# A change to a kernel

A Trainium2 kernel in Tile. Each change is traced through the code before it is run; then its result is given, and at the end why.

## The inputs

From the reference program:

~~~python
D_MODEL = 1024
BATCH = 1
SEQ = 256
DEPTH = 2
N_MIXERS = 2
HEAD_DIM = 64
FOX_HEADS = D_MODEL // HEAD_DIM
DIL_HEADS = D_MODEL // HEAD_DIM
DIL_CONFIGS = ((128, 1), (512, 4), (2048, 16))
N_DIL_GROUPS = len(DIL_CONFIGS)
ROPE_THETA = 500000.0
ROPE_DIM = HEAD_DIM // 4
D_FF = 2816
Q_BLOCK = 128
EPS = 1e-6
MACARON_WEIGHT = 0.5
N_SUBLAYERS = 3
N_FOX_LAYERS = (DEPTH + 1) // 2
N_DIL_LAYERS = DEPTH // 2
FOX_IN = 3 * FOX_HEADS * HEAD_DIM + FOX_HEADS
DIL_IN = N_DIL_GROUPS * 3 * DIL_HEADS * HEAD_DIM
kernel_name = "hybrid_fox_dilated_macaron_adaln"
_drawn_inputs = setup_inputs
def setup_inputs(seed: int = 0) -> dict:
    key = jax.random.key(seed)
    ks = jax.random.split(key, 20)
    D = D_MODEL
    nrm = jax.random.normal
    x = nrm(ks[0], (BATCH, SEQ, D), jnp.float32)
    c = nrm(ks[1], (BATCH, D), jnp.float32)
    offs = jax.random.randint(ks[2], (BATCH, 1), 0, 4096, dtype=jnp.int32)
    positions = (offs + jnp.arange(SEQ, dtype=jnp.int32)[None, :]).astype(jnp.int32)
    mod_w = nrm(ks[3], (DEPTH, D, N_SUBLAYERS * 3 * D), jnp.float32) * (0.5 * D ** -0.5)
    mod_b = nrm(ks[4], (DEPTH, N_SUBLAYERS * 3 * D), jnp.float32) * 0.01
    norm_g = 1.0 + 0.02 * nrm(ks[5], (DEPTH, N_SUBLAYERS, D), jnp.float32)
    ffn_w_gate = nrm(ks[6], (DEPTH, 2, D, D_FF), jnp.float32) * D ** -0.5
    ffn_w_up = nrm(ks[7], (DEPTH, 2, D, D_FF), jnp.float32) * D ** -0.5
    ffn_w_down = nrm(ks[8], (DEPTH, 2, D_FF, D), jnp.float32) * D_FF ** -0.5
    fox_w_in = nrm(ks[9], (N_FOX_LAYERS, D, FOX_IN), jnp.float32) * D ** -0.5
    fox_b_f = jax.random.uniform(ks[10], (N_FOX_LAYERS, FOX_HEADS), jnp.float32, 1.0, 6.0)
    fox_q_g = 1.0 + 0.02 * nrm(ks[11], (N_FOX_LAYERS, HEAD_DIM), jnp.float32)
    fox_k_g = 1.0 + 0.02 * nrm(ks[12], (N_FOX_LAYERS, HEAD_DIM), jnp.float32)
    fox_w_out = nrm(ks[13], (N_FOX_LAYERS, FOX_HEADS * HEAD_DIM, D), jnp.float32) * (FOX_HEADS * HEAD_DIM) ** -0.5
    dil_w_in = nrm(ks[14], (N_DIL_LAYERS, D, DIL_IN), jnp.float32) * D ** -0.5
    dil_q_g = 1.0 + 0.02 * nrm(ks[15], (N_DIL_LAYERS, N_DIL_GROUPS, HEAD_DIM), jnp.float32)
    dil_k_g = 1.0 + 0.02 * nrm(ks[16], (N_DIL_LAYERS, N_DIL_GROUPS, HEAD_DIM), jnp.float32)
    dil_w_out = nrm(ks[17], (N_DIL_LAYERS, DIL_HEADS * HEAD_DIM, D), jnp.float32) * (DIL_HEADS * HEAD_DIM) ** -0.5
    return {"x": x, "c": c, "positions": positions, "mod_w": mod_w, "mod_b": mod_b,
            "norm_g": norm_g, "ffn_w_gate": ffn_w_gate, "ffn_w_up": ffn_w_up,
            "ffn_w_down": ffn_w_down, "fox_w_in": fox_w_in, "fox_b_f": fox_b_f,
            "fox_q_g": fox_q_g, "fox_k_g": fox_k_g, "fox_w_out": fox_w_out,
            "dil_w_in": dil_w_in, "dil_q_g": dil_q_g, "dil_k_g": dil_k_g, "dil_w_out": dil_w_out}
def setup_inputs(seed=0):
    import zlib
    import numpy as np
    out = dict(_drawn_inputs(seed))
    spreads = {}
    factors = {'mod_b': 5.295,
     'norm_g': 8.0,
     'fox_q_g': 8.0,
     'fox_k_g': 8.0,
     'dil_q_g': 8.0,
     'dil_k_g': 8.0}
    for name, (base, spread) in spreads.items():
        noise = np.random.default_rng([zlib.crc32(name.encode()), seed]).standard_normal(out[name].shape)
        drawn = base * np.exp(spread * noise) if base else spread * noise
        out[name] = __import__('jax').numpy.asarray(drawn.astype(out[name].dtype))
    for name, factor in factors.items():
        out[name] = (out[name] * factor).astype(out[name].dtype)
    return out
~~~

## The kernel

This version passes the check below. Parts that the changes do not touch are left out, as marked.

~~~python
import heapq
from collections import deque
from contextlib import ExitStack
import concourse.bass as bass
import concourse.tile as tile
from concourse import mybir
from concourse._compat import with_exitstack
F32 = mybir.dt.float32
F32R = mybir.dt.float32r
I32 = mybir.dt.int32
BF16 = mybir.dt.bfloat16
AF = mybir.ActivationFunctionType
OP = mybir.AluOpType
AX = mybir.AxisListType
P = 128
D = 1024
S = 256
NT = S // P
KT = D // P
DFF = 2816
NF = DFF // P
H = 16
HD = 64
HG = 4
ROPE = 8
lo8, hi8 = slice(0, ROPE), slice(ROPE, 2 * ROPE)
OPEN_PE = 0
OPEN_GROUPS = (2, 2, 2, 2)
OPEN_HEAD = 4
OPEN_HOLD = 2
LO_BUFS = 2
T_FOX = 3
T_DIL = 3
PV_FOX = 2
PV_DIL = 2
FOX_FIRST = (6, 7, 7, 7)
FOX_PV = (0, 0, 14, 0)
CUM_DELAY = 8
FOX_ORDER = (("v", 0), ("qk", 0), ("qk", 1), ("v", 1), ("qk", 2), ("qk", 3), ("v", 2), ("v", 3))
DIL_FIRST = 8
DIL_PV = 14
WBUFS = 7
LAG = 4
FIRST = 4
TURN1 = 3
PUMP_FFN = 50
PUMP_FOX = 32
PUMP_DIL = 70
MOD_DELAY = 4
ACT_DELAY = 3
NORM_FOX = 5
NORM_DIL = 6
RAWS = 4
AHEAD = 6
MAN = 0
RI_DELAY = 1
SLACK = 50000.0
AT_LEAST = 2
BEHIND = 2
SLIP = 1000.0
REL = 1
QUIET0 = 5
QUIET1 = 0
QUIETM = 8
HEAD_GAP = 2
MODS_A = ((0, 0, 2), (0, 1, 0), (0, 1, 1))
MODS_FOX = ((0, 1, 2), (0, 2, 0), (0, 2, 1))
MODS_B = ((0, 2, 2), (1, 0, 0), (1, 0, 1))
MODS_B2 = ((1, 0, 2), (1, 1, 0), (1, 1, 1))
MODS_DIL = ((1, 1, 2), (1, 2, 0), (1, 2, 1))
MODS_C = ((1, 2, 2),)
NG = H // HG
CUM = P
GW = HG * HD
DIL = ((128, 1), (512, 4), (2048, 16))
ND = len(DIL)
EPS = 1e-6
NEG = -1.0e30
BIG = 3.0e38
MAGIC = 12582912.0
INV_FREQ = ("0x1.0000000000000p+0", "0x1.8d275e0000000p-3", "0x1.3411900000000p-5", "0x1.ddee9c0000000p-8",
            "0x1.72ba440000000p-10", "0x1.1f91f00000000p-12", "0x1.be21880000000p-15", "0x1.5a0f4e0000000p-17")
INV_2PI = (0.1591796875, -2.4743378162384033e-05, -1.0300027497578412e-09)
TWO_PI = 6.283185307179586
PI_IN = 3.1415925
@with_exitstack
def trunk_kernel(ctx, tc, x_in, c_in, positions, mod_w, mod_b, norm_g, w_gate, w_up, w_down,
                 fox_w_in, fox_b_f, fox_q_g, fox_k_g, fox_w_out,
                 dil_w_in, dil_q_g, dil_k_g, dil_w_out, out, n_sub=6):
    nc = tc.nc
    const = ctx.enter_context(tc.tile_pool(name="const", bufs=1))
    main = ctx.enter_context(tc.tile_pool(name="main", bufs=1))
    rawp = ctx.enter_context(tc.tile_pool(name="raw", bufs=1))
    wp = ctx.enter_context(tc.tile_pool(name="wp", bufs=WBUFS))
    dp = ctx.enter_context(tc.tile_pool(name="dp", bufs=1, space=bass.MemoryType.DRAM))
    ps = ctx.enter_context(tc.tile_pool(name="ps", bufs=1, space=bass.MemoryType.PSUM))
    engines = mybir.EngineType
    ctx.enter_context(tc.manual_schedule(engines={engines.PE, engines.SP}))
    def in_order(on=True):
        return tc.manual_schedule(engines={engines.DVE, engines.Activation, engines.Pool}) if on else ExitStack()
    clock = {"pe": 0.0, "dve": 0.0, "act": 0.0}
    def size(ap):
        n = 1
        for d in ap.shape[1:]:
            n *= d
        return n
    def pe_cost(name, out, ins):
        if name == "transpose":
            return size(out) * 0.86
        return size(out) / 2.4 * (4 if ins[0].dtype == F32 else 1) + 5
    class Timed:
        def __init__(self, key, engine, cost):
            self.key, self.engine, self.cost = key, engine, cost
        def __getattr__(self, name):
            fn = getattr(self.engine, name)
            def run(*args, **kw):
                out = args[0] if args else kw["out"]
                if self.key != "pe":
                    clock[self.key] = max(clock[self.key], clock["pe"] - SLIP)
                clock[self.key] += self.cost(name, out, args[1:])
                return fn(*args, **kw)
            return run
    pe = Timed("pe", nc.tensor, pe_cost)
    dve = Timed("dve", nc.vector, lambda name, out, ins: size(out) * 1.045 + 65)
    act = Timed("act", nc.scalar, lambda name, out, ins: size(out) * 0.92 + 30)
    def late(key):
        return clock[key] > clock["pe"] + SLACK
    def bank():
        return ps.tile([P, 512], F32, tag="bank", bufs=8, name="bank")
    def bank4():
        return ps.tile([P, 4, P], F32, tag="bank", bufs=8, name="bank4")
    now = [0]
    events = []
    def at(delay, fn, mod=False):
        heapq.heappush(events, (now[0] + delay, seq(), fn, mod))
    seq_n = [0]
    def seq():
        seq_n[0] += 1
        return seq_n[0]
    def tick():
        now[0] += 1
        weights.advance()
        while events and events[0][0] <= now[0]:
            heapq.heappop(events)[2]()
    def spread_out(delay, steps):
        def run():
            try:
                next(steps)
                at(2, run)
            except StopIteration:
                pass
        at(delay, run)
    def dram(t, off, ap):
        return bass.AP(tensor=t.tensor, offset=t.offset + off, ap=ap)
    ident = const.tile([P, P], F32, name="ident")
# ... lines 156 to 158 left out
    ones = const.tile([P, P], F32R, name="ones")
    nc.gpsimd.memset(ones.bitcast(F32), 1.0)
    mhalf = const.tile([P, 8], F32, name="mhalf")
    nc.gpsimd.memset(mhalf, -0.5)
    x = []
    for t in range(NT):
        x.append(main.tile([P, D], F32, tag=f"x{t}", name=f"x{t}"))
    hTh = [main.tile([P, KT, P], F32R, name=f"hTh{t}") for t in range(NT)]
    hTl = [main.tile([P, KT, P], F32R, name=f"hTl{t}") for t in range(NT)]
    ccols = const.tile([P, 1, KT], F32, name="ccols")
    gbcol = const.tile([P, 3, KT], F32, name="gbcol")
    ccol, (g00, shift_b, scale_b) = ccols[:, 0, :], (gbcol[:, i, :] for i in range(3))
    quiet = [0, 0]
    class Weights:
        def __init__(self):
            self.plan, self.raws, self.parts, self.stamps = [], [], [], []
            self.loaded = self.hi = self.lo = self.used = self.live = 0
            self.started = False
        def load(self):
            if self.loaded < len(self.plan):
                shape, loads = self.plan[self.loaded]
                raw = rawp.tile([P] + shape, F32, tag="raw", bufs=RAWS, name="raw")
                for view, src in loads(raw):
                    nc.sync.dma_start(view, src)
                self.raws.append(raw)
                self.loaded += 1
        def start(self):
            self.started = True
            for _ in range(RAWS):
                self.load()
        def split_hi(self):
            shape = self.plan[self.hi][0]
            wh = wp.tile([P] + shape, F32R, tag="wh", name="wh")
            wl = wp.tile([P] + shape, F32R, tag="wl", name="wl")
            act.copy(wh, self.raws[self.hi])
            self.parts.append((wh, wl))
            self.stamps.append(now[0])
            self.hi += 1
            self.live += 1
        def split_lo(self):
            wh, wl = self.parts[self.lo]
            dve.tensor_sub(wl, self.raws[self.lo], wh.bitcast(F32))
            self.lo += 1
            self.load()
        def advance(self):
            if self.started and now[0] >= quiet[0]:
                if self.lo < self.hi and self.stamps[self.lo] < now[0] and (
                        self.lo < self.used + AT_LEAST or not late("dve")):
                    self.split_lo()
                if self.hi < min(self.used + AHEAD, self.loaded) and self.live < WBUFS and (
                        self.hi < self.used + AT_LEAST + 1 or not late("act")):
                    self.split_hi()
        def need(self):
            self.used += 1
            while self.lo < self.used:
                if self.hi == self.lo:
                    self.split_hi()
                self.split_lo()
            return self.parts[self.used - 1]
        def release(self):
            def run():
                self.live -= 1
            at(REL, run)
    weights = Weights()
    mods = {}
    class Mods:
        def __init__(self, order):
            self.steps = [(v, k) for v in order for k in range(KT)]
            self.loaded, self.done, self.open = 0, 0, 0
            self.raws, self.biases, self.dst = deque(), deque(), {}
        def start(self):
            z = main.tile([P, D], F32, name="bias")
            nc.gpsimd.memset(z, 0.0)
            self.bias_tile = z
            self.bias(0)
            self.load()
            self.load()
        def bias(self, step):
            if step < len(self.steps):
                l, s, j = self.steps[step][0]
                col = (s * 3 + j) * D
                nc.sync.dma_start(self.bias_tile[0:1, :], mod_b[l:l + 1, col:col + D])
        def load(self):
            if self.loaded < len(self.steps):
                (l, s, j), k = self.steps[self.loaded]
                col = (s * 3 + j) * D
                raw = rawp.tile([P, D], F32, tag="mraw", bufs=2, name="mraw")
                nc.sync.dma_start(raw, mod_w[l, k * P:(k + 1) * P, col:col + D])
                self.raws.append(raw)
                self.loaded += 1
        def run(self):
            v, k = self.steps[self.done]
            l, s, j = v
            if k == 0:
                assert not self.open
                self.open += 1
                self.acc = main.tile([P, D], F32, tag="acc", bufs=1, name="acc")
            acc, raw = self.acc, self.raws.popleft()
            dve.scalar_tensor_tensor(acc, raw, ccol[:, k:k + 1], self.bias_tile if k == 0 else acc,
                                           op0=OP.mult, op1=OP.add)
            self.done += 1
            self.load()
            if k == 0:
                self.bias(self.done - 1 + KT)
            elif k == 2:
                dst = main.tile([P, D], F32, tag=f"mod{j}", name=f"mod{j}")
# ... lines 265 to 269 left out
        def finish(self, v, acc):
            def hi():
                if weights.live >= WBUFS:
                    return at(1, hi)
                ah = wp.tile([P, D], F32R, tag="wh", name="wh")
                al = wp.tile([P, D], F32R, tag="wl", name="wl")
                weights.live += 1
                act.copy(ah, acc)
                at(1, lambda: lo(ah, al))
            def lo(ah, al):
                dve.tensor_sub(al, acc, ah.bitcast(F32))
                for h in range(2):
                    sl = slice(h * 512, (h + 1) * 512)
                    at(MOD_DELAY, lambda sl=sl, h=h: spread(sl, ah[:, sl], al[:, sl], h))
            def spread(sl, ah, al, h):
# ... lines 285 to 288 left out
                if v[2] == 1:
                    dve.scalar_tensor_tensor(dst[:, sl], bp, 1.0, dst[:, sl], op0=OP.add, op1=OP.mult)
                elif v[2] == 2 and v[1] != 1:
                    act.activation(dst[:, sl], bp, AF.Copy, scale=0.5)
# ... lines 293 to 299 left out
        def __init__(self, vectors, units):
            self.n, self.units, self.done, self.seen = len(vectors) * KT, units, 0, 0
        def __call__(self):
            self.seen += 1
            self.go(min(self.n, -(-self.n * self.seen // self.units)))
        def go(self, want, force=False):
            if self.done < want and now[0] >= quiet[1] and (
                    force or self.done < want - BEHIND or not late("dve")):
                if vectors.open and vectors.steps[vectors.done][1] == 0:
                    return
                vectors.run()
                self.done += 1
        def flush(self):
            while self.done < self.n or vectors.open:
                self.go(self.n, True)
                tick()
    vectors = Mods(MODS_A + MODS_FOX + MODS_B + MODS_B2 + MODS_DIL + MODS_C)
    def mm3(o, ah, al, wh, wl, first, last):
        pe.matmul(o, ah, wh, start=first, stop=False)
        pe.matmul(o, ah, wl, start=False, stop=False)
        pe.matmul(o, al, wh, start=False, stop=last)
    def square(t, h, ss):
        junk = main.tile([P, 512], BF16, tag="junk", bufs=2, name="junk")
        act.activation(junk, x[t][:, h * 512:(h + 1) * 512], AF.Square, scale=1.0 / 32.0,
                             accum_out=ss[:, h:h + 1])
    def rms_scale(ss):
        ms = main.tile([P, 1], F32, tag="msq", bufs=4, name="msq")
        dve.scalar_tensor_tensor(ms, ss[:, 0:1], EPS, ss[:, 1:2], op0=OP.add, op1=OP.add)
        rs = main.tile([P, 1], F32, tag="rs", bufs=4, name="rs")
        nc.gpsimd.tensor_tensor(rs, ms, mhalf[:, 0:1], op=OP.pow)
        return rs
    class Boundary:
        def __init__(self, t, ys, l, s):
            self.t, self.ys, self.gate = t, ys, mods[l, s, 2]
            self.next = (l, s + 1) if s < 2 else (l + 1, 0)
            self.last = self.next[0] * 3 + self.next[1] >= n_sub
            self.ss = main.tile([P, 2], F32, tag="ss", bufs=4, name="ss")
            self.g, self.u = {}, {}
        def half(self, h):
            return slice(h * 512, (h + 1) * 512)
        def gated(self, h):
            self.g[h] = main.tile([P, 512], F32, tag="gy", bufs=2, name="gy")
            dve.tensor_mul(self.g[h], self.ys[h], self.gate[:, self.half(h)])
        def add(self, h):
            t, sl = self.t, self.half(h)
            dve.tensor_add(x[t][:, sl], x[t][:, sl], self.g[h])
            if self.last:
                dst = out[0].rearrange("(j r) d -> r j d", r=NT)[t] if n_sub > 3 else out[0, t * P:(t + 1) * P, :]
                nc.sync.dma_start(dst[:, sl], x[t][:, sl])
            else:
                square(t, h, self.ss)
        def gain(self, h):
            if not self.last:
                self.u[h] = main.tile([P, 512], F32, tag="u", bufs=3, name="u")
                dve.tensor_mul(self.u[h], x[self.t][:, self.half(h)], mods[self.next + (1,)][:, self.half(h)])
        def root(self):
            if not self.last:
                self.rs = rms_scale(self.ss)
        def scale(self, h):
            if not self.last:
                dve.scalar_tensor_tensor(self.u[h], self.u[h], self.rs, mods[self.next + (0,)][:, self.half(h)],
                                               op0=OP.mult, op1=OP.add)
        def turn(self, h, low=True):
            if self.last:
                return
            t, tp, ks = self.t, bank4(), slice(h * 4, (h + 1) * 4)
            for k in range(4):
                pe.transpose(tp[:, k, :], self.u[h][:, k * P:(k + 1) * P], ident)
            act.copy(hTh[t][:, ks, :], tp)
            self.low = lambda: dve.tensor_sub(hTl[t][:, ks, :], tp, hTh[t][:, ks, :].bitcast(F32))
            if low:
                self.low()
    def two_tiles(n, n_first, products, pump):
        ready = []
        def run(i, t):
            products(i, ready[i], t)
            tick()
        def both(i):
            run(i, 1)
            weights.release()
# ... lines 380 to 388 left out
    def plan_out(n_k, src):
        for k in range(n_k):
            weights.plan.append(([D], lambda raw, k=k: [(raw, src[k * P:(k + 1) * P, :])]))
    def out_phase(n_k, ah, al, l, s, pump, ready=None):
        ys = [[bank() for _ in range(2)] for _ in range(NT)]
        def products(k, w, t, halves=(0, 1)):
            while ready is not None and (k, t) not in ready:
                tick()
            for h in halves:
                sl = slice(h * 512, (h + 1) * 512)
                mm3(ys[t][h], ah(t, k), al(t, k), w[0][:, sl], w[1][:, sl], k == 0, k == n_k - 1)
# ... lines 400 to 403 left out
        def last_units(t, h):
            for i in range(LAG):
                if len(ws) <= i:
                    ws.append(weights.need())
                products(n_k - LAG + i, ws[i], t, (h,))
                if t == 1 and h == 1:
                    weights.release()
                if i % 2:
                    tick()
        last_units(0, 0)
        b0.gated(0)
        b0.add(0)
        b0.gain(0)
        last_units(0, 1)
        quiet[0] = now[0] + QUIET0
        b0.gated(1)
        b0.add(1)
        b0.gain(1)
        b0.root()
# ... lines 423 to 426 left out
        at(2, lambda: b1.gated(0))
        at(3, lambda: b1.add(0))
        at(3, lambda: b0.last or b0.low())
        last_units(1, 0)
        last_units(1, 1)
        quiet[0:2] = now[0] + QUIET1, now[0] + QUIETM
        b1.gated(1)
        b1.add(1)
        b1.gain(0)
        b1.root()
# ... lines 437 to 442 left out
    def plan_ffn(l, i, opened):
        wg, wu = w_gate[l, i], w_up[l, i]
        def rows(src, u, c0, n):
            return src[2 * u * P:(2 * u + 2) * P, c0:c0 + n].rearrange("(k p) n -> p k n", p=P)
        for c, (c0, src) in enumerate((c0, src) for c0 in range(0, 2560, 512) for src in (wg, wu)):
            if c >= opened:
                for u in range(KT // 2):
                    weights.plan.append(([2, 512], lambda raw, u=u, c0=c0, src=src: [(raw, rows(src, u, c0, 512))]))
        for u in range(KT // 2):
            weights.plan.append(([2, 512], lambda raw, u=u: [(raw[:, :, 0:256], rows(wg, u, 2560, 256)),
                                                             (raw[:, :, 256:512], rows(wu, u, 2560, 256))]))
        plan_out(NF, w_down[l, i])
    def ffn(l, i, s, pool, n_first, new_mods, permute=False, opening=None):
        pump = Pump(new_mods, PUMP_FFN)
        aTh = pool.tile([P, NT, NF, P], F32R, tag="aTh", name="aTh")
        aTl = pool.tile([P, NT, NF, P], F32R, tag="aTl", name="aTl")
        def proj(lead=0):
            o = [bank() for _ in range(NT)]
            def products(u, w, t):
                for kk in range(2):
                    k = 2 * u + kk
                    mm3(o[t], hTh[t][:, k, :], hTl[t][:, k, :], w[0][:, kk, :], w[1][:, kk, :], k == 0, k == KT - 1)
            two_tiles(KT // 2, lead, products, pump)
            return o
        def silu(gp, n):
            sg = pool.tile([P, 512], F32, tag="sg", bufs=4, name="sg")
            act.activation(sg[:, 0:n], gp, AF.Silu)
            return sg
        def evacuate(dh, dl, src):
            act.copy(dh, src)
            dve.tensor_sub(dl, src, dh.bitcast(F32))
# ... lines 474 to 509 left out
    def open_trunk(wg, wu, pool):
        c8 = pool.tile([KT, P], F32, name="c8")
        gb8 = pool.tile([3 * KT, P], F32, name="gb8")
        warm = pool.tile([P, 8], F32, name="warm")
# ... lines 514 to 521 left out
        def columns(rows, n, cols):
            cps = bank()
            pe.transpose(cps[:, 0:n * KT], rows, ident[0:n * KT, 0:n * KT])
            dve.tensor_copy(cols.rearrange("p a k -> p (a k)"), cps[:, 0:n * KT])
        columns(c8, 1, ccols)
        xT = pool.tile([P, NT, KT, P], F32, name="xT")
# ... lines 528 to 534 left out
        def normalize(t):
            ss = main.tile([P, 2], F32, tag="ss", bufs=4, name="ss")
# ... lines 537 to 539 left out
            def half(h):
                xn = main.tile([P, 512], F32, tag="u", bufs=3, name="u")
                dve.tensor_scalar(xn, x[t][:, h * 512:(h + 1) * 512], rs, None, op0=OP.mult)
                tp = bank4()
                for k in range(4):
                    pe.transpose(tp[:, k, :], xn[:, k * P:(k + 1) * P], ident)
                act.copy(xT[:, t, h * 4:(h + 1) * 4, :], tp)
            return [lambda: half(0), lambda: half(1)]
        def load_mod(q, rows):
            k0, n = groups[q]
            for k in range(rows.start, rows.stop, 2):
                raw = pool.tile([P, 2, 2, 2 * P], F32, tag="oraw", bufs=8, name="oraw")
                for i in range(2):
                    one = raw[:, i, :, 0:n * P]
                    nc.sync.dma_start(one, dram(mod_w, (k + i) * P * 9 * D + k0 * P, [[9 * D, P], [D, 2], [1, n * P]]))
                    raws[q, k + i] = one
        def load_weights(q):
            k0, n = groups[q]
            for k in range(k0, k0 + n):
                rows = slice(k * P, (k + 1) * P)
                raw = rawp.tile([P, 2, 512], F32, tag="raw", bufs=RAWS, name="raw")
                nc.sync.dma_start(raw[:, 0], wg[rows, 0:512])
                nc.sync.dma_start(raw[:, 1], wu[rows, 0:512])
                ws[0, k] = raw
                if k % 2 == 0:
                    raw = rawp.tile([P, 2, 512], F32, tag="raw", bufs=RAWS, name="raw")
                    nc.sync.dma_start(raw, wg[k * P:(k + 2) * P, 512:1024].rearrange("(k p) n -> p k n", p=P))
                    ws[1, k] = raw
        def split(key):
            raw = ws[key]
            wh = wp.tile([P, 2, 512], F32R, tag="wh", name="wh")
            wl = wp.tile([P, 2, 512], F32R, tag="wl", name="wl")
            act.copy(wh, raw)
            dve.tensor_sub(wl, raw, wh.bitcast(F32))
            ws[key] = wh, wl
            uses[key] = NT * (1 + key[0])
            weights.live += 1
        accs = {}
        def reduce(q, rows, extra=()):
            n = groups[q][1]
            for k in rows:
                if k < 2:
                    accs[q, k] = pool.tile([P, 2, 2 * P], F32, tag=f"cacc{k}", bufs=2, name=f"cacc{k}")[:, :, 0:n * P]
                    dve.tensor_scalar(accs[q, k], raws[q, k], ccol[:, k:k + 1], None, op0=OP.mult)
                else:
                    dve.scalar_tensor_tensor(accs[q, k % 2], raws[q, k], ccol[:, k:k + 1], accs[q, k % 2],
                                                   op0=OP.mult, op1=OP.add)
                if extra:
                    extra.pop(0)()
        def modulate(q, between):
# ... lines 590 to 600 left out
            sb = pool.tile([P, 2, 2], F32, tag="sb", bufs=4, name="sb")
            dve.scalar_tensor_tensor(sb[:, 1, 0:n], cp[:, n:2 * n], 1.0, scale_b[:, ks], op0=OP.add, op1=OP.add)
            dve.tensor_mul(sb[:, 1, 0:n], sb[:, 1, 0:n], g00[:, ks])
            dve.tensor_add(sb[:, 0, 0:n], cp[:, 0:n], shift_b[:, ks])
            hk = pool.tile([P, NT, 2, P], F32, tag="hk", bufs=2, name="hk")
            for i in range(n):
                dve.tensor_scalar(hk[:, :, i, :], xT[:, :, k0 + i], sb[:, 1, i:i + 1], sb[:, 0, i:i + 1],
                                        op0=OP.mult, op1=OP.add)
            for t in range(NT):
                opened[0] = act.copy(hTh[t][:, ks, :], hk[:, t, 0:n])
                opened[1] = dve.tensor_sub(hTl[t][:, ks, :], hk[:, t, 0:n], hTh[t][:, ks, :].bitcast(F32))
        def pieces(q):
            k0, n = groups[q]
            r = []
            for k in range(k0, k0 + n):
                for t in range(NT):
                    r.append((k, t, [(0, k, 0, 0), (0, k, 1, 1)]))
            for t in range(NT):
                r.append((k0, t, [(1, k - k % 2, k % 2, 2) for k in range(k0, k0 + n)]))
            return r
        def products(piece):
            k, t, parts = piece
            for w, wk, i, o in parts:
                wh, wl = ws[w, wk]
                kk = k if w == 0 else wk + i
                mm3(outs[o][t], hTh[t][:, kk, :], hTl[t][:, kk, :], wh[:, i], wl[:, i], kk == 0, kk == KT - 1)
            for key in {p[0:2] for p in parts}:
                uses[key] -= 1 if key[0] == 0 else len(parts)
                if not uses[key]:
                    weights.release()
            tick()
        def keys(q):
            k0, n = groups[q]
            return [kw for k in range(k0, k0 + n) for kw in ([(0, k), (1, k)] if k % 2 == 0 else [(0, k)])]
        nq = len(groups)
        head, rest = range(0, OPEN_HEAD), range(OPEN_HEAD, KT - OPEN_PE)
        load_mod(0, range(KT))
        load_weights(0)
        halves = normalize(0) + normalize(1)
        reduce(0, range(KT - OPEN_PE), halves)
        columns(gb8, 3, gbcol)
        backlog = []
        for q in range(nq):
            todo = keys(q)
            if q:
                load_weights(q)
                reduce(q, rest)
            def between():
                split(todo.pop(0))
            modulate(q, between)
            while todo:
                split(todo.pop(0))
            if q + 1 < nq:
                load_mod(q + 1, range(KT))
                reduce(q + 1, head)
            else:
                weights.start()
            for piece in backlog:
                products(piece)
            todo = pieces(q)
            cut = len(todo) if q == nq - 1 else max(0, len(todo) - OPEN_HOLD)
            for piece in todo[:cut]:
                products(piece)
            backlog = todo[cut:]
        return outs
    def causal(ap, nblk, base):
        nc.gpsimd.affine_select(out=ap, in_=ap, compare_op=OP.is_ge, fill=NEG, base=base,
                                pattern=[[-1, nblk * P]], channel_multiplier=1)
    def head_norm(o, pool, then):
        sq = pool.tile([P, 8, HD], F32, tag="sq", bufs=1, name="sq")
        act.activation(sq.rearrange("p a b -> p (a b)"), o, AF.Square, scale=0.125)
        ms = pool.tile([P, 8], F32, tag="hms", bufs=3, name="hms")
        dve.tensor_reduce(ms, sq, axis=AX.X, op=OP.add)
        nc.gpsimd.tensor_scalar(ms, ms, EPS, None, op0=OP.add)
        rs = pool.tile([P, 8], F32, tag="hrs", bufs=3, name="hrs")
        nc.gpsimd.tensor_tensor(rs, ms, mhalf, op=OP.pow)
        def scale():
            qn = pool.tile([P, 8, HD], F32, tag="qn", bufs=2, name="qn")
            dve.tensor_tensor(qn, o.rearrange("p (a b) -> p a b", b=HD),
                                    rs[:, :, None].to_broadcast([P, 8, HD]), op=OP.mult)
            then(qn)
        at(HEAD_GAP, scale)
    def head_transpose(qn, qT, kT, t, gain):
        tp = bank4()
        for b in range(4):
            pe.transpose(tp[:, b, :], qn[:, 2 * b:2 * b + 2, :].rearrange("p a b -> p (a b)"), ident)
        tok = slice(t * P, (t + 1) * P)
        dve.tensor_scalar(qT[:, :, tok], tp[:, 0:2, :], gain, None, op0=OP.mult)
        act.copy(kT[:, :, tok], tp[:, 2:4, :])
    def attention(g, first, gap, delays, pv_first, logits, mask, vblk, oTh, oTl, done, pool):
        steps = [(i, t) for i in range(HG) for t in range(NT)]
        ob = [None] * NT
        sums = pool.tile([P, NT, HG], F32, tag="sums", bufs=2, name="sums")
        pts = {}
        def scores(i, t):
            n, m = mask(t)
            lg = bank()
            logits(i, t, lg)
            lo = pool.tile([P, 512], F32, tag="lo", bufs=LO_BUFS, name="lo")
            nm = pool.tile([P, 1], F32, tag="nm", bufs=4, name="nm")
            dve.tensor_tensor_reduce(out=lo[:, 0:n], in0=lg[:, 0:n], in1=m, scale=-1.0, scalar=BIG,
                                           op0=OP.add, op1=OP.min, accum_out=nm)
            act.activation(lo[:, 0:n], lo[:, 0:n], AF.Exp, bias=nm, scale=-1.0,
                                 accum_out=sums[:, t, i:i + 1])
            pts[i, t] = lo
        def turn(i, t):
            n, _ = mask(t)
            nb = n // P
            lo = pts[i, t]
            tp = bank4()
            for b in range(nb):
                pe.transpose(tp[:, b, :], lo[:, b * P:(b + 1) * P], ident)
            pt = pool.tile([P, 4, P], F32, tag="pt", bufs=4, name="pt")
            act.copy(pt[:, 0:nb, :], tp[:, 0:nb, :])
            pts[i, t] = pt
        def values(i, t):
            if ob[0] is None:
                ob[0] = ps.tile([P, HG // 2, NT, P], F32, tag="bank", bufs=8, name="obank")
            o = ob[0][(i % 2) * HD:(i % 2 + 1) * HD, i // 2, t, :]
            vb = vblk(i, t)
            for b, v in enumerate(vb):
                pe.matmul(o, v, pts[i, t][:, b, :], start=b == 0, stop=b == len(vb) - 1)
        def close():
            ri = pool.tile([P, NT, HG], F32, tag="ri", bufs=2, name="ri")
            dve.reciprocal(ri, sums)
            wide = pool.tile([P, NT, HG, HD], F32, tag="on", bufs=2, name="wide")
            act.copy(wide, ri[:, :, :, None].to_broadcast([P, NT, HG, HD]))
            at(RI_DELAY, lambda: normalize(wide))
        def normalize(wide):
            rb = ps.tile([P, HG // 2, NT, P], F32, tag="bank", bufs=8, name="rbank")
            for pair in range(HG // 2):
                for t in range(NT):
                    cols = wide[:, t, 2 * pair:2 * pair + 2, :].rearrange("p a b -> p (a b)")
                    pe.matmul(rb[:, pair, t, :], cols, ident, start=True, stop=True)
            on = pool.tile([P, HG // 2, NT, P], F32, tag="on", bufs=2, name="on")
            act.copy(on, rb)
            dve.tensor_mul(on, ob[0], on)
            ks = slice(2 * g, 2 * g + 2)
            for t in range(NT):
                act.copy(oTh[t][:, ks, :], on[:, :, t, :])
                dve.tensor_sub(oTl[t][:, ks, :], on[:, :, t, :], oTh[t][:, ks, :].bitcast(F32))
                done.update(((2 * g, t), (2 * g + 1, t)))
        for s, (i, t) in enumerate(steps):
            base = first + s * gap
            at(base, lambda i=i, t=t: scores(i, t))
            at(base + delays[0], lambda i=i, t=t: turn(i, t))
            at(max(pv_first + s * gap, base + sum(delays)), lambda i=i, t=t: values(i, t))
        at(max(pv_first, first + sum(delays)) + (len(steps) - 1) * gap, close)
    def plan_in(w, cols, kk):
        def loads(raw, u):
            r, c = [], 0
            for c0, n in cols:
                r.append((raw[:, :, c:c + n], w[u * kk * P:(u + 1) * kk * P, c0:c0 + n].rearrange("(k p) n -> p k n", p=P)))
                c += n
            return r
        for u in range(KT // kk):
            weights.plan.append(([kk, sum(n for _, n in cols)], lambda raw, u=u: loads(raw, u)))
    def in_proj(width, kk, pump, n_first=0):
        o = [bank() for _ in range(NT)]
        def products(u, wt, t):
            for i in range(kk):
                k = u * kk + i
                mm3(o[t][:, 0:width], hTh[t][:, k, :], hTl[t][:, k, :], wt[0][:, i, :], wt[1][:, i, :],
                    k == 0, k == KT - 1)
        two_tiles(KT // kk, n_first, products, pump)
        return o
    def fox_tables():
        masks = []
        for t in range(NT):
            m = const.tile([P, (t + 1) * P], F32, name=f"fmask{t}")
            nc.gpsimd.memset(m, 0.0)
            causal(m, t + 1, t * P)
            masks.append(m)
        tri = const.tile([P, P], F32, name="tri")
        nc.gpsimd.memset(tri, -1.0)
        nc.gpsimd.affine_select(out=tri, in_=tri, compare_op=OP.is_ge, fill=0.0, base=0,
                                pattern=[[1, P]], channel_multiplier=-1)
        neg1 = const.tile([P, P], F32, name="neg1")
        nc.gpsimd.memset(neg1, -1.0)
        idr = const.tile([CUM, H], F32R, name="idr")
        nc.gpsimd.memset(idr.bitcast(F32), 0.0)
        for r in (0, 2 * H):
            dve.tensor_copy(idr[r:r + H, :], ident[r:r + H, r:r + H])
        gcol = const.tile([P, 2], F32, name="fgcol")
        for i, gsrc in enumerate((fox_q_g, fox_k_g)):
            for r in range(2):
                nc.sync.dma_start(gcol[r * HD:(r + 1) * HD, i:i + 1], gsrc.rearrange("o d -> d o"))
        bf = const.tile([P, NT, H], F32, name="bf")
        for t in range(NT):
            nc.sync.dma_start(bf[:, t, :], dram(fox_b_f, 0, [[0, P], [1, H]]))
        yield
        gain = const.tile([P, 1], F32, name="fgain")
        dve.scalar_tensor_tensor(gain, gcol[:, 0:1], HD ** -0.5, gcol[:, 1:2], op0=OP.mult, op1=OP.mult)
        tabs["fox"] = masks, tri, neg1, idr, gain, bf
    def plan_fox():
        w = fox_w_in[0]
        for kind, g in FOX_ORDER:
            if kind == "v":
                plan_in(w, [(2 * D + g * GW, GW)] + ([(3 * D, H)] if g == 0 else []), 2 if g == 0 else 4)
            else:
                plan_in(w, [(g * GW, GW), (D + g * GW, GW)], 2)
        plan_out(KT, fox_w_out[0])
    def fox(l, pool, n_first):
        pump = Pump(MODS_FOX, PUMP_FOX)
        masks, tri, neg1, idr, gain, bf = tabs["fox"]
        done = set()
        oTh = [pool.tile([P, KT, P], F32R, tag=f"oTh{t}", name=f"oTh{t}") for t in range(NT)]
        oTl = [pool.tile([P, KT, P], F32R, tag=f"oTl{t}", name=f"oTl{t}") for t in range(NT)]
        fl = pool.tile([P, NT, CUM], F32, name="fl")
        nc.gpsimd.memset(fl, 0.0)
        ncum = pool.tile([CUM, S], F32R, name="ncum")
        def forget(v):
            z = pool.tile([P, NT, H], F32, name="fz")
            for t in range(NT):
                dve.tensor_add(z[:, t, :], v[t][:, GW:GW + H], bf[:, t, :])
            e = pool.tile([P, NT, H], F32, name="fe")
            dve.scalar_tensor_tensor(e, z, -1.0, z, op0=OP.mult, op1=OP.max)
            act.activation(e, e, AF.Exp, scale=-1.0)
            u = pool.tile([P, NT, H], F32, name="fu")
            ln = pool.tile([P, NT, H], F32, name="fln")
            d = pool.tile([P, NT, H], F32, name="fd")
            ru = pool.tile([P, NT, H], F32, name="fru")
            def log():
                dve.tensor_scalar(u, e, 1.0, None, op0=OP.add)
                act.activation(ln, u, AF.Ln)
                dve.scalar_tensor_tensor(d, u, -1.0, e, op0=OP.add, op1=OP.subtract)
                dve.reciprocal(ru, u)
                dve.tensor_mul(d, d, ru)
            def close():
                dve.tensor_sub(ln, d, ln)
                for r in (0, 2 * H):
                    dve.scalar_tensor_tensor(fl[:, :, r:r + H], z, 0.0, ln, op0=OP.min, op1=OP.add)
            at(2, log)
            at(4, close)
        def cumulate():
            for t in range(NT):
                cols = slice(t * P, (t + 1) * P)
                cp = bank()[0:CUM, 0:P]
                for b in range(t + 1):
                    pe.matmul(cp, fl[:, b, :], tri if b == t else neg1, start=b == 0, stop=b == t)
                act.copy(ncum[:, cols], cp)
                low = slice(2 * H, 3 * H)
                dve.tensor_sub(ncum[low, cols], cp[low, :], ncum[low, cols].bitcast(F32))
        def heads(g, qT, kT):
            def logits(i, t, lg):
                h = g * HG + i
                lo_p, pair, n = (i % 2) * HD, i // 2, (t + 1) * P
                pe.matmul(lg[:, 0:S], idr[:, h:h + 1].to_broadcast([CUM, P]), ncum, start=True, stop=False)
                pe.matmul(lg[:, 0:n], qT[lo_p:lo_p + HD, pair, t * P:(t + 1) * P],
                          kT[lo_p:lo_p + HD, pair, 0:n], start=False, stop=True)
            return (logits, lambda t: ((t + 1) * P, masks[t]),
                    lambda i, t: [vt[g][b][:, i * HD:(i + 1) * HD] for b in range(t + 1)])
        vt = {}
        qkT = {}
        def do_v(g):
            lead = n_first if g == 0 else 0
            vp = in_proj(GW + (H if g == 0 else 0), 2 if g == 0 else 4, pump, lead)
            v = [pool.tile([P, GW], F32, tag=f"v{t}", bufs=3, name=f"v{t}") for t in range(NT)]
            for t in range(NT):
                act.copy(v[t], vp[t][:, 0:GW])
            if g == 0:
                forget(vp)
                at(CUM_DELAY, cumulate)
            vt[g] = v
        def do_qk(g):
            qk = in_proj(2 * GW, 2, pump)
            qT = pool.tile([P, 2, S], F32, tag="qT", bufs=2, name="qT")
            kT = pool.tile([P, 2, S], F32, tag="kT", bufs=2, name="kT")
            for t in range(NT):
                head_norm(qk[t], pool, lambda qn, t=t: at(
                    NORM_FOX + t - HEAD_GAP, lambda: head_transpose(qn, qT, kT, t, gain)))
            qkT[g] = qT, kT
        def do_heads(g):
            attention(g, FOX_FIRST[g], 1, (T_FOX, PV_FOX), FOX_PV[g], *heads(g, *qkT[g]), oTh, oTl, done, pool)
        for kind, g in FOX_ORDER:
            if kind == "v":
                do_v(g)
            else:
                do_qk(g)
                do_heads(g)
        out_phase(KT, lambda t, k: oTh[t][:, k, :], lambda t, k: oTl[t][:, k, :], l, 1, pump, done)
    def rope_tables(pool, cpool):
        n8 = ROPE
        def tiny(name, dt=F32):
            return pool.tile([P, NT, n8], dt, name=name)
        pi = pool.tile([P, NT], I32, name="posi")
        for t in range(NT):
            nc.sync.dma_start(pi[:, t:t + 1], positions[0].rearrange("(j r o) -> r j o", r=NT, o=1)[t])
        yield
        pf = pool.tile([P, NT], F32, name="posf")
        dve.tensor_copy(pf, pi)
        inv = pool.tile([P, n8], F32, name="inv")
        for j in range(n8):
            nc.gpsimd.memset(inv[:, j:j + 1], float.fromhex(INV_FREQ[j]))
        ang = tiny("ang")
        dve.tensor_tensor(ang, pf[:, :, None].to_broadcast([P, NT, n8]),
                                inv[:, None, :].to_broadcast([P, NT, n8]), op=OP.mult)
        ah = tiny("angh", F32R)
        dve.tensor_copy(ah, ang)
        al = tiny("angl")
        dve.tensor_sub(al, ang, ah.bitcast(F32))
        rnd = tiny("rnd")
        def wrap(v):
            dve.tensor_scalar(rnd, v, MAGIC, None, op0=OP.add)
            dve.tensor_scalar(rnd, rnd, MAGIC, None, op0=OP.subtract)
            dve.tensor_sub(v, v, rnd)
            yield
        turns = tiny("turns")
        term = tiny("term")
        first = True
        for cst in reversed(INV_2PI):
            for part in (al, ah.bitcast(F32)):
                o = turns if first else term
                dve.tensor_scalar(o, part, cst, None, op0=OP.mult)
                yield from wrap(o)
                if not first:
                    dve.tensor_add(turns, turns, term)
                    yield from wrap(turns)
                first = False
        res = []
        for name, shift in (("cos", 0.25), ("sin", 0.0)):
            a = tiny(name)
            dve.tensor_scalar(a, turns, shift, None, op0=OP.add)
            yield from wrap(a)
            dve.tensor_scalar(a, a, TWO_PI, PI_IN, op0=OP.mult, op1=OP.min)
# ... lines 926 to 930 left out
    def dil_tables():
        pool = const
        gb = main.tile([P, 2, ND, HD], F32, tag="gy", bufs=2, name="gb")
        gcol = pool.tile([P, 2, ND], F32, name="gcol")
        for i, gsrc in enumerate((dil_q_g, dil_k_g)):
            nc.sync.dma_start(gb[:, i], dram(gsrc, 0, [[0, P], [HD, ND], [1, HD]]))
            for r in range(2):
                nc.sync.dma_start(gcol[r * HD:(r + 1) * HD, i, :], gsrc[0].rearrange("g d -> d g"))
        cos, sin = yield from rope_tables(pool, const)
        gain = pool.tile([P, ND], F32, name="gain")
        dve.scalar_tensor_tensor(gain, gcol[:, 0], HD ** -0.5, gcol[:, 1], op0=OP.mult, op1=OP.mult)
        for r in range(2):
            dve.memset(gain[r * HD:r * HD + 2 * ROPE, :], HD ** -0.5)
        ctab = pool.tile([P, NT, ND, 2, 2 * ROPE], F32, name="ctab")
        stab = pool.tile([P, NT, ND, 2, 2 * ROPE], F32, name="stab")
        for t in range(NT):
            for i in range(2):
                cb = cos[:, t, None, :].to_broadcast([P, ND, ROPE])
                sb = sin[:, t, None, :].to_broadcast([P, ND, ROPE])
                dve.tensor_tensor(ctab[:, t, :, i, lo8], gb[:, i, :, lo8], cb, op=OP.mult)
                dve.tensor_tensor(ctab[:, t, :, i, hi8], gb[:, i, :, hi8], cb, op=OP.mult)
                dve.scalar_tensor_tensor(stab[:, t, :, i, lo8], gb[:, i, :, hi8], -1.0, sb,
                                               op0=OP.mult, op1=OP.mult)
                dve.tensor_tensor(stab[:, t, :, i, hi8], gb[:, i, :, lo8], sb, op=OP.mult)
                yield
        masks = [pool.tile([P, 4, P], F32, name=f"dmask{t}") for t in range(NT)]
        its = {}
        for b in range(2, 4):
            its[b] = main.tile([P, P], I32, tag="junk", bufs=2, name="mi")
            nc.gpsimd.iota(its[b], pattern=[[-1, P]], base=P, channel_multiplier=1)
        yield
        for b in range(2, 4):
            d = DIL[b - 1][1]
            assert d % NT == 0
            dve.tensor_scalar(its[b], its[b], d // NT - 1, None, op0=OP.bitwise_and)
            for t in range(NT):
                dve.tensor_scalar(masks[t][:, b, :], its[b], 0.0, NEG, op0=OP.not_equal, op1=OP.mult)
            yield
        for t in range(NT):
            m = masks[t]
            for b in range(4):
                window = DIL[max(b - 1, 0)][0]
                off = t - b if b < 2 else 0
                if b < 2:
                    nc.gpsimd.memset(m[:, b, :], 0.0)
                nc.gpsimd.affine_select(out=m[:, b, :], in_=m[:, b, :], compare_op=OP.is_ge, fill=NEG, base=off,
                                        pattern=[[-NT, P]], channel_multiplier=NT)
                if window < S:
                    nc.gpsimd.affine_select(out=m[:, b, :], in_=m[:, b, :], compare_op=OP.is_ge, fill=NEG,
                                            base=window - off, pattern=[[NT, P]], channel_multiplier=-NT)
        tabs["dil"] = masks, ctab, stab, gain
    def plan_dil():
        w = dil_w_in[0]
        def col(g, i, hg):
            return (g * 3 + i) * D + hg * GW
        for hg in range(NG):
            for g in range(ND):
                plan_in(w, [(col(g, 0, hg), GW), (col(g, 1, hg), GW)], 2)
            plan_in(w, [(col(0, 2, hg), GW), (col(1, 2, hg), GW)], 2)
            plan_in(w, [(col(2, 2, hg), GW)], 4)
        plan_out(KT, dil_w_out[0])
    def dilated(l, pool, n_first):
        pump = Pump(MODS_DIL, PUMP_DIL)
        masks, ctab, stab, gain = tabs["dil"]
        done = set()
        oTh = [pool.tile([P, KT, P], F32R, tag=f"oTh{t}", name=f"oTh{t}") for t in range(NT)]
        oTl = [pool.tile([P, KT, P], F32R, tag=f"oTl{t}", name=f"oTl{t}") for t in range(NT)]
        def rope(qn, t, g):
            q4 = qn.rearrange("p (i h) d -> p i h d", i=2)
            a = pool.tile([P, 2, HG, 2 * ROPE], F32, tag="ra", bufs=2, name="ra")
            b = pool.tile([P, 2, HG, 2 * ROPE], F32, tag="rb", bufs=2, name="rb")
            def tab(tb, sl, n):
                return tb[:, t, g, :, None, sl].to_broadcast([P, 2, HG, n])
            both = slice(0, 2 * ROPE)
            dve.tensor_tensor(a, q4[:, :, :, both], tab(ctab, both, 2 * ROPE), op=OP.mult)
            dve.tensor_tensor(b[:, :, :, lo8], q4[:, :, :, hi8], tab(stab, lo8, ROPE), op=OP.mult)
            dve.tensor_tensor(b[:, :, :, hi8], q4[:, :, :, lo8], tab(stab, hi8, ROPE), op=OP.mult)
            dve.tensor_tensor(q4[:, :, :, both], a, b, op=OP.add)
        def heads(qTs, kTs, vs):
            def logits(i, t, lg):
                lo_p, pair = (i % 2) * HD, i // 2
                c = 0
                for g in range(ND):
                    keys = slice(0, S) if g == 0 else slice(t * P, (t + 1) * P)
                    n = keys.stop - keys.start
                    pe.matmul(lg[:, c:c + n], qTs[g][lo_p:lo_p + HD, pair, t * P:(t + 1) * P],
                                     kTs[g][lo_p:lo_p + HD, pair, keys], start=True, stop=True)
                    c += n
            def vblk(i, t):
                hs = slice(i * HD, (i + 1) * HD)
                return [vs[0][0][:, hs], vs[1][0][:, hs], vs[t][1][:, hs], vs[t][2][:, hs]]
            return logits, lambda t: (4 * P, masks[t].rearrange("p b n -> p (b n)")), vblk
        for hg in range(NG):
            last = hg == NG - 1
            qTs, kTs = [], []
            for g in range(ND):
                qk = in_proj(2 * GW, 2, pump, n_first if hg == 0 and g == 0 else 0)
                qT = pool.tile([P, 2, S], F32, tag=f"qT{g}", bufs=1, name=f"qT{g}")
                kT = pool.tile([P, 2, S], F32, tag=f"kT{g}", bufs=1, name=f"kT{g}")
                for t in range(NT):
                    def then(qn, t=t, g=g, qT=qT, kT=kT):
                        rope(qn, t, g)
                        at(NORM_DIL + t - HEAD_GAP,
                           lambda: head_transpose(qn, qT, kT, t, gain[:, g:g + 1]))
                    head_norm(qk[t], pool, then)
                qTs.append(qT)
                kTs.append(kT)
            vs = [[] for _ in range(NT)]
            attention(hg, DIL_FIRST, 1 if last else 2, (T_DIL, PV_DIL), DIL_PV, *heads(qTs, kTs, vs), oTh, oTl, done, pool)
            vp = in_proj(2 * GW, 2, pump)
            for t in range(NT):
                v = pool.tile([P, 2, GW], F32, tag=f"v{t}", bufs=1, name=f"v{t}")
                act.copy(v.rearrange("p g n -> p (g n)"), vp[t])
                vs[t] += [v[:, 0, :], v[:, 1, :]]
            vp = in_proj(GW, 4, pump)
            for t in range(NT):
                v = pool.tile([P, GW], F32, tag=f"w{t}", bufs=1, name=f"w{t}")
                act.copy(v, vp[t][:, 0:GW])
                vs[t].append(v)
        out_phase(KT, lambda t, k: oTh[t][:, k, :], lambda t, k: oTl[t][:, k, :], l, 1, pump, done)
    def permute_tokens():
        half = P // NT
        spill = dp.tile([S, D], F32, name="spill")
        for t in range(NT):
            nc.sync.dma_start(spill[t * P:(t + 1) * P, :], x[t])
        def reload():
            for r in range(NT):
                x[r] = main.tile([P, D], F32, tag=f"x{r}", name=f"xp{r}")
                nc.sync.dma_start(x[r], spill.rearrange("(j r) d -> r j d", r=NT)[r])
        at(4, reload)
    tabs = {}
    plan_ffn(0, 0, 3)
    plan_fox()
    plan_ffn(0, 1, 0)
    plan_ffn(1, 0, 0)
    plan_dil()
    plan_ffn(1, 1, 0)
    with tc.tile_pool(name="open", bufs=1) as op, in_order():
        opening = open_trunk(w_gate[0, 0], w_up[0, 0], op)
    with tc.tile_pool(name="ffnA", bufs=1) as fp, in_order(MAN & 1):
        vectors.start()
        spread_out(12, fox_tables())
        ffn(0, 0, 0, fp, 0, MODS_A, opening=opening)
    if n_sub == 1:
        return
    with tc.tile_pool(name="fox", bufs=1) as ap, in_order(MAN & 4):
        fox(0, ap, FIRST)
    if n_sub == 2:
        return
    with tc.tile_pool(name="ffnB", bufs=1) as fp, in_order(MAN & 2):
        at(20, permute_tokens)
        ffn(0, 1, 2, fp, FIRST, MODS_B, permute=True)
        if n_sub == 3:
            return
        spread_out(12, dil_tables())
        ffn(1, 0, 0, fp, FIRST, MODS_B2)
    if n_sub == 4:
        return
    with tc.tile_pool(name="dil", bufs=1) as ap, in_order(MAN & 8):
# ... lines 1090 to 1092 left out
    with tc.tile_pool(name="ffnC", bufs=1) as fp, in_order(MAN & 2):
        ffn(1, 1, 2, fp, FIRST, MODS_C)
_INS = ['x', 'c', 'positions', 'mod_w', 'mod_b', 'norm_g', 'ffn_w_gate', 'ffn_w_up', 'ffn_w_down',
        'fox_w_in', 'fox_b_f', 'fox_q_g', 'fox_k_g', 'fox_w_out',
        'dil_w_in', 'dil_q_g', 'dil_k_g', 'dil_w_out']
_OUTS = [((1, S, D), 'float32')]
def build(inputs, **kw):
# ... lines 1100 to 1103 left out
    for name in _INS:
        a = _np.ascontiguousarray(inputs[name])
        arrays[f"in_{name}_dram"] = a
        args.append(nc.dram_tensor(f"in_{name}_dram", a.shape, mybir.dt.from_np(a.dtype), kind="ExternalInput").ap())
    for i, (shape, dtype) in enumerate(_OUTS):
        dt = mybir.dt.from_np(_np.dtype(dtype))
        args.append(nc.dram_tensor(f"out_{i}_dram", shape, dt, kind="ExternalOutput").ap())
# ... lines 1111 to 1113 left out
def kernel(**inputs):
    from concourse.bass_utils import run_bass_kernel_spmd as _run
    nc, arrays = build(inputs)
    r = _run(nc, [arrays], core_ids=[0])
    return r.results[0]["out_0_dram"]
~~~

## The check

Each version is built for the chip and then run in the instruction-level simulator with its race detector on. The run must end, and the outputs must be finite and agree with the reference within bounds. A version can fail by a data race, a semaphore race, a deadlock, NaN or inf, wrong values, a read of memory that it has not written, or a refusal by the build. The simulator fills memory that was never written with NaN and refuses most reads of bytes that still belong to an earlier tile. Tile gives a tile its slot at its first write; tiles of one tag take their slots in the order in which the code first writes them, while other ready work may be reordered; a deadlock over slots is found when the kernel is built.

## Change 1, to the kernel above

~~~diff
--- before.py
+++ after.py
@@ -33,12 +33,12 @@
 T_DIL = 3
 PV_FOX = 2
 PV_DIL = 2
-FOX_FIRST = (6, 7, 7, 7)
+FOX_FIRST = (7, 7, 7, 7)
 FOX_PV = (0, 0, 14, 0)
 CUM_DELAY = 8
 FOX_ORDER = (("v", 0), ("qk", 0), ("qk", 1), ("v", 1), ("qk", 2), ("qk", 3), ("v", 2), ("v", 3))
-DIL_FIRST = 8
-DIL_PV = 14
+DIL_FIRST = 12
+DIL_PV = 20
 WBUFS = 7
 LAG = 4
 FIRST = 4
@@ -49,7 +49,7 @@
 MOD_DELAY = 4
 ACT_DELAY = 3
 NORM_FOX = 5
-NORM_DIL = 6
+NORM_DIL = 9
 RAWS = 4
 AHEAD = 6
 MAN = 0
@@ -680,7 +680,9 @@
                                     rs[:, :, None].to_broadcast([P, 8, HD]), op=OP.mult)
             then(qn)
         at(HEAD_GAP, scale)
+    turned = set()
     def head_transpose(qn, qT, kT, t, gain):
+        turned.add((id(qT), t))
         tp = bank4()
         for b in range(4):
             pe.transpose(tp[:, b, :], qn[:, 2 * b:2 * b + 2, :].rearrange("p a b -> p (a b)"), ident)
@@ -843,6 +845,7 @@
                 dve.tensor_sub(ncum[low, cols], cp[low, :], ncum[low, cols].bitcast(F32))
         def heads(g, qT, kT):
             def logits(i, t, lg):
+                assert all((id(qT), q) in turned for q in range(t + 1))
                 h = g * HG + i
                 lo_p, pair, n = (i % 2) * HD, i // 2, (t + 1) * P
                 pe.matmul(lg[:, 0:S], idr[:, h:h + 1].to_broadcast([CUM, P]), ncum, start=True, stop=False)
@@ -1008,6 +1011,7 @@
             dve.tensor_tensor(q4[:, :, :, both], a, b, op=OP.add)
         def heads(qTs, kTs, vs):
             def logits(i, t, lg):
+                assert all((id(q), r) in turned for q in qTs for r in range(NT))
                 lo_p, pair = (i % 2) * HD, i // 2
                 c = 0
                 for g in range(ND):
~~~

### Trace

1. Hunks in order.
 - `FOX_FIRST[0]` 6→7, `DIL_FIRST` 8→12, `DIL_PV` 14→20: event delays for `scores`, `turn`, `values`, `close`, hence tags `lo`, `pt`, `bank`, `on`, `sums`.
 - `NORM_DIL` 6→9: delay of `head_transpose`, hence `qn`, `qT{g}`, `kT{g}`.
 - `turned` set: Python bookkeeping, filled in `head_transpose`.
 - Two `assert`s in the fox and dilated `logits`: checked while the program is traced; no instruction.

2. Do the asserts hold? Fox: `at(HEAD_GAP, scale)` and then `NORM_FOX + t - HEAD_GAP` place transposes at +5 and +6 after the projection. `attention` is called at the same tick; scores (0,0) run at +7 and (0,1) at +8. Dilated: the g=2 transposes run at +2+7+t, which is +9 and +10; scores begin at +12. The earlier groups are done sooner. Keys use `id(qT)` of the same object, held in `qkT` or `qTs`. Both asserts are true.

3. Tag `qn`, 2 slots, with the longer `NORM_DIL`. Group g writes its two at +2 and transposes them at +9 and +10. The next projection takes 4 units × 2 ticks = 8, so its `scale` falls at +10. Do four exist at once? The heap orders by (time, seq): the t=1 transpose was pushed at +2, the next `scale` at +8, so the transpose is issued first. Two slots suffice, exactly.

4. Tags `qT{g}`, `kT{g}`, 1 slot. For head groups 0 to 2 the gap is 2, so scores run at 12, 14, …, 26. The next group's g=0 projection ends at 8+4+8 = +20, and its transposes write at +29 and +30. The last read at +26 is issued before.

5. Values need `vs[t]` with all three entries: two appended at +8 and one at +12. Values run at max(20+2s, 17+2s) = 20+2s, last at +34. The single-slot `v{t}` is rewritten at +36+8 = +44. `close` is at +34 after the last values by seq, normalize at +35, the next `attention` call at +36. No overlap of `ob` with the next group's.

6. Tag `pt`, 4 slots. With gap 2: turns at 15, 17, 19, then values(0) at 20: three live. With the last group's gap 1: turns at 15, 16, 17, 18, 19 and values(0) at 20, so five are written in code order before the first is read. Does this close a cycle? The fifth `act.copy(pt...)` waits for values(0), a later PE instruction. It hangs only if PE cannot reach values(0).

7. PE order there: tick 19 has turn(4), scores(7); tick 20 has values(0), turn(5). turn(4) needs `lo` 4 and a bank, not the stuck copy. scores(7) needs a bank; its DVE step waits on `lo` 5, freed by turn(5). values(0) needs pt 0, filled long before, and the `obank` slot. Banks then: four `ys`, tp(4), lg(7), obank = 7 of 8; one modulation bank would make 8. lg(6) is freed once turn(4) has read `lo` 4. So values(0) runs, pt 4 gets its slot, tp(4) frees, turn(5) follows, and values(1) at 21 releases pt 5's slot. ACT and DVE are outside the manual order here (`MAN & 8` is 0), so a copy lacking a slot does not hold other ready ACT work. The wait resolves.

8. Out phase of the last group: k 0 to 5 are already in `done`; k 6 and 7 arrive when normalize runs at +28. `while ... (k, t) not in ready: tick()` keeps ticking and events keep firing, so tracing ends. Parts of `out_phase` and `two_tiles` are left out; this uses the printed loop only.

9. Steady dilated banks around +20 to +22, modulation banks aside: two qk of g=0, two of g=1, obank, a logits bank or two, one tp: at most 8, and those logits and tp banks free without later PE work, since with gap 2 turn(s) at 15+2s precedes scores(s+2) at 16+2s.

10. Fox group 0: scores 7..14, turns 10..17, values 12..19, close 19, normalize 20. Group 1's first values are also at 20 and come first by seq, so two obanks and rbank coexist: two qk, two obanks, lg(4), tp(2), lg(5) make 7, and rbank 8; turn(2) also frees lg(4). rbank's release needs only ACT and DVE. `sums` has two slots, enough. `cumulate` at +8 from the v projection coincides with qk(0)'s end, before scores at +7 more. `FOX_PV[2]` gives turns at 10..13 before values at 14: four live, as many as slots.

11. Weighing: every moved read still follows its write in tracing order, and Tile supplies the semaphores. The riskiest new access is the fifth `pt` write in the last dilated group; `at(max(pv_first + s * gap, ...` puts values(0) on PE right behind it with nothing ahead needing that copy. A slot deadlock is the remaining risk; a pass is forecast.

Verdict before the run: it passes the check (chance of passing: 84 in 100).

### Result

The version passed the check.

## Why change 1 passed

A near version read memory that it had not written, or went out of bounds:

~~~text
RuntimeError: Attempt to read data for sbuf tensor qT2_7105 (id: 1322) accessed memory that's potentially conflicting with
  - aTl_5043 (line 458, id: 954)
~~~

From that version to this one:

~~~diff
--- before.py
+++ after.py
@@ -38,6 +38,6 @@
 CUM_DELAY = 8
 FOX_ORDER = (("v", 0), ("qk", 0), ("qk", 1), ("v", 1), ("qk", 2), ("qk", 3), ("v", 2), ("v", 3))
-DIL_FIRST = 8
-DIL_PV = 15
+DIL_FIRST = 12
+DIL_PV = 20
 WBUFS = 7
 LAG = 4
@@ -46,5 +46,5 @@
 PUMP_FFN = 50
 PUMP_FOX = 32
-PUMP_DIL = 60
+PUMP_DIL = 70
 MOD_DELAY = 4
 ACT_DELAY = 3
@@ -681,5 +681,7 @@
             then(qn)
         at(HEAD_GAP, scale)
+    turned = set()
     def head_transpose(qn, qT, kT, t, gain):
+        turned.add((id(qT), t))
         tp = bank4()
         for b in range(4):
@@ -844,4 +846,5 @@
         def heads(g, qT, kT):
             def logits(i, t, lg):
+                assert all((id(qT), q) in turned for q in range(t + 1))
                 h = g * HG + i
                 lo_p, pair, n = (i % 2) * HD, i // 2, (t + 1) * P
@@ -1009,4 +1012,5 @@
         def heads(qTs, kTs, vs):
             def logits(i, t, lg):
+                assert all((id(q), r) in turned for q in qTs for r in range(NT))
                 lo_p, pair = (i % 2) * HD, i // 2
                 c = 0
~~~

The place most easily broken is the dilated `logits`, which reads `qTs[g]` and `kTs[g]` for all three groups. Transposes of g=2 are issued at 2 + (9 + t - 2), that is +9 and +10 after its projection. Those of g=1, a projection of 8 ticks earlier, come at +1 and +2. `attention` is called at +0, and `DIL_FIRST = 12` puts the first scores at +12, behind all of them.

The near version shares `NORM_DIL = 9`, which its diff does not list, but has `DIL_FIRST = 8`. Scores (0,0) were thus issued at +8, one tick before `head_transpose` first wrote `qT2`. In the first head group no write of `qT2` preceded that read. The message names exactly `qT2` against `aTl`, a tile of an earlier pool; that the reading instruction is the scores matmul is likely, as the message does not name it.

The rule comes from the code and the message: a read traced before its write has no write to wait for. Tracing order is the only protection. The new dilated `assert` would stop such a trace while it is being built (not run). In the kernel before the change, `NORM_DIL = 6` gave +6 and +7 against scores at +8.

On a chip. No chip run of this version is shown, and a pass in the simulator leaves that open.

The trace in hindsight. The forecast was right. Step 2 decided it: it set +9 and +10 against +12 and found both asserts true. The result settles the slot doubts of steps 6, 7 and 10 for the build and the simulator: the fifth `pt` write before values(0), and the fox banks around +20, closed no cycle. Step 8 rested on an `out_phase` and a `two_tiles` that are partly left out, as it said; the 8 ticks per projection depend on that same loop. Step 11 ranked the `pt` slot as the riskiest access, whereas the near version's failure lies in the order that step 2 had checked.

To carry over. When a delay such as `NORM_DIL` moves the writes of a tile in a tick-scheduled Tile kernel, recompute the last write's tick against the first read's tick for every group, the last group above all.
